# A change to a kernel

A Trainium2 kernel in Tile. Each change is traced through the code before it is run; then its result is given, and at the end why.

## The inputs

From the reference program:

~~~python
D_MODEL = 1024
BATCH = 1
SEQ = 512
DEPTH = 2
GRID_W = 64
CTX_LEN = 256
N_MIXERS = 3
N_HEADS = 16
N_KV_HEADS = 4
HEAD_DIM = 64
Q_PER_KV = N_HEADS // N_KV_HEADS
WINDOW = 128
ATTN_BLOCK = 128
ATTN_SCALE = HEAD_DIM ** -0.5
ROPE_BASE = 10000.0
ROPE_FREQS = HEAD_DIM // 4
CHUNK = 128
GMLP_WIDTH = D_MODEL
GMLP_GROUPS = 8
GMLP_GROUP_DIM = GMLP_WIDTH // GMLP_GROUPS
CONV_WIDTH = 3
N_EXPERTS = 16
N_EXPERT_GROUPS = 4
EXPERTS_PER_GROUP = N_EXPERTS // N_EXPERT_GROUPS
TOP_K = 2
D_EXPERT = 512
MOE_BLOCK = 128
ALPHA = (2 * DEPTH) ** 0.25
BETA = (8 * DEPTH) ** -0.25
LN_EPS = 1e-5
kernel_name = "hybrid_dit_interleaved_moe"
_drawn_inputs = setup_inputs
def setup_inputs(seed: int = 0) -> dict:
    key = jax.random.key(seed)
    keys = jax.random.split(key, 32)
    kgen = (keys[i] for i in range(32))
    D = D_MODEL
    def nrm(shape, scale):
        return jax.random.normal(next(kgen), shape, jnp.float32) * scale
    n_a = len(range(0, DEPTH, N_MIXERS))
    n_b = len(range(1, DEPTH, N_MIXERS))
    n_c = len(range(2, DEPTH, N_MIXERS))
    qkv_width = (N_HEADS + 2 * N_KV_HEADS) * HEAD_DIM
    return {
        "x": nrm((BATCH, SEQ, D), 1.0),
        "c": nrm((BATCH, D), 1.0),
        "ctx": nrm((BATCH, CTX_LEN, D), 1.0),
        "c_ctx": nrm((D,), 1.0),
        "w_mod": nrm((DEPTH, D, 6 * D), 0.5 * D ** -0.5),
        "b_mod": nrm((DEPTH, 6 * D), 0.02),
        "ln1_g": 1.0 + nrm((DEPTH, D), 0.02),
        "ln1_b": nrm((DEPTH, D), 0.02),
        "ln2_g": 1.0 + nrm((DEPTH, D), 0.02),
        "ln2_b": nrm((DEPTH, D), 0.02),
        "router_w": nrm((D, N_EXPERTS), D ** -0.5),
        "router_bias": nrm((N_EXPERTS,), 0.01),
        "moe_w1": nrm((DEPTH, N_EXPERTS, D, D_EXPERT), D ** -0.5),
        "moe_w3": nrm((DEPTH, N_EXPERTS, D, D_EXPERT), D ** -0.5),
        "moe_w2": nrm((DEPTH, N_EXPERTS, D_EXPERT, D), BETA * D_EXPERT ** -0.5),
        "a_w_qkv": nrm((n_a, D, qkv_width), D ** -0.5),
        "a_w_o": nrm((n_a, N_HEADS * HEAD_DIM, D), BETA * (N_HEADS * HEAD_DIM) ** -0.5),
        "a_sink": nrm((n_a, N_HEADS), 0.5),
        "b_w_in": nrm((n_b, D, 2 * GMLP_WIDTH), D ** -0.5),
        "b_b_in": nrm((n_b, 2 * GMLP_WIDTH), 0.02),
        "b_ln_g": 1.0 + nrm((n_b, GMLP_WIDTH), 0.02),
        "b_ln_b": nrm((n_b, GMLP_WIDTH), 0.02),
        "b_w_s": nrm((n_b, GMLP_GROUPS, CHUNK, CHUNK), 0.5 * CHUNK ** -0.5),
        "b_b_s": 1.0 + nrm((n_b, CHUNK, GMLP_GROUPS), 0.02),
        "b_w_out": nrm((n_b, GMLP_WIDTH, D), BETA * GMLP_WIDTH ** -0.5),
        "c_w_in": nrm((n_c, D, 3 * D), D ** -0.5),
        "c_w_conv": nrm((n_c, CONV_WIDTH, D), CONV_WIDTH ** -0.5),
        "c_w_out": nrm((n_c, D, D), BETA * D ** -0.5),
    }
def setup_inputs(seed=0):
    import zlib
    import numpy as np
    out = dict(_drawn_inputs(seed))
    spreads = {}
    factors = {'ctx': 5.907,
     'b_mod': 3.123,
     'a_sink': 64.0,
     'b_b_in': 8.0,
     'b_ln_g': 64.0,
     'b_ln_b': 64.0,
     'b_b_s': 38.935,
     'router_bias': 2.708}
    for name, (base, spread) in spreads.items():
        noise = np.random.default_rng([zlib.crc32(name.encode()), seed]).standard_normal(out[name].shape)
        drawn = base * np.exp(spread * noise) if base else spread * noise
        out[name] = jnp.asarray(drawn.astype(out[name].dtype))
    for name, factor in factors.items():
        out[name] = (out[name] * factor).astype(out[name].dtype)
    return out
~~~

## The kernel

This version passes the check below. Parts that the changes do not touch are left out, as marked.

~~~python
import math
from contextlib import ExitStack, contextmanager
import concourse.bass as bass
import concourse.tile as tile
from concourse import mybir
from concourse._compat import with_exitstack
F32 = mybir.dt.float32
F32R = mybir.dt.float32r
BF = mybir.dt.bfloat16
I32 = mybir.dt.int32
AF = mybir.ActivationFunctionType
OP = mybir.AluOpType
AX = mybir.AxisListType
ALPHA = 4.0 ** 0.25
EPS = 1e-5
D = 1024
T = 512
NT = 4
E = 16
NX = 14
# ... lines 21 to 27 stand in the diff
C_MP, C_MN, C_TRI, C_SEL, C_SELX, C_END = 1072, 1200, 1328, 1456, 1584, 1712
def make_consts():
    import numpy as np
    a = np.zeros((128, C_END), np.float32)
    i = np.arange(128)
    a[:, C_ID:C_ID + 128] = np.eye(128)
    a[:, C_MP:C_MP + 128] = np.where(i[None, :] < i[:, None], NEG, 0.0)
    a[:, C_MN:C_MN + 128] = np.where(i[None, :] > i[:, None], NEG, 0.0)
    tok = np.arange(T)
    fr = np.power(np.float32(10000.0), -np.arange(16, dtype=np.float32) / np.float32(16))
    ar = (tok // 64).astype(np.float32)[:, None] * fr[None, :]
    ac = (tok % 64).astype(np.float32)[:, None] * fr[None, :]
# ... lines 40 to 44 left out
    a[:, C_IOTA:C_IOTA + 128] = i[None, :]
# ... lines 46 to 55 left out
    a[:, C_MISC + 8:C_MISC + 24] = np.where(j < NX, j * 128, ZR + 128 * (j - NX))[None, :]
    return a
@with_exitstack
def hybrid_kernel(ctx: ExitStack, tc: tile.TileContext, A, out, dbg=None, stop=None):
    nc = tc.nc
    dbg = dbg or {}
    V, SC, PE, GP, SP = nc.vector, nc.scalar, nc.tensor, nc.gpsimd, nc.sync
    cst = ctx.enter_context(tc.tile_pool(name="cst", bufs=1))
    S = ctx.enter_context(tc.tile_pool(name="s", bufs=NS))
    XP = ctx.enter_context(tc.tile_pool(name="xp", bufs=6))
    sm = ctx.enter_context(tc.tile_pool(name="sm", bufs=1))
    ps = ctx.enter_context(tc.tile_pool(name="ps", bufs=2, space=bass.MemoryType.PSUM))
    dr = ctx.enter_context(tc.tile_pool(name="dr", bufs=1, space=bass.MemoryType.DRAM))
# ... lines 69 to 73 left out
    def slot(shape, dt=F32, nm="s"):
        return S.tile(shape, dt, name=f"{nm}{nid()}", tag="s")
    def xslot(shape, dt=F32, nm="x"):
        return XP.tile(shape, dt, name=f"{nm}{nid()}", tag="x")
# ... lines 78 to 81 left out
    def uslot(shape, dt=F32, nm="u"):
        return PP[0].tile(shape, dt, name=f"{nm}{nid()}", tag="u")
    def psA():
        return ps.tile([128, 1024], F32, name=f"pa{nid()}", tag="A", bufs=2)
    def psB():
        return ps.tile([128, 512], F32, name=f"pb{nid()}", tag="B", bufs=2)
    def psT(dt=F32):
        return ps.tile([128, 512], dt, name=f"pt{nid()}", tag="T", bufs=2)
    def small(shape, dt=F32, nm="m", bufs=2):
        return sm.tile(shape, dt, name=f"{nm}_{nid()}", tag=nm, bufs=bufs)
    def tt2(shape, dt=F32, nm="t"):
        return sm.tile(shape, dt, name=f"{nm}_{nid()}", tag="t2", bufs=9)
    dump = lambda name, ap: SP.dma_start(dbg[name], ap) if name in dbg else None
    pieces = [("mod", 0, j) for j in range(16)]
    pieces += [("cT", 0), ("cT", 1)] + [("qkv", j) for j in range(4)]
    pieces += [("xT", j) for j in range(4)]
    pieces += [("qkv", j) for j in range(4, 12)]
    for j in range(16, 48):
        pieces += [("mt", 0, j)]
        if j >= 34 and j % 2:
            pieces += [("zero", NX + (j - 34) // 2)]
    pieces += [("mt", 1, j) for j in range(16)]
    pieces += [("wo", j) for j in range(8)]
# ... lines 105 to 115 stand in the diff
    for j in range(4):
        pieces += [("winv", 4 + j)] + [("mt", 1, 24 + 2 * j + i) for i in range(2)]
    pieces += [("ws",)]
    for j in range(8):
        pieces += [("winu", j)] + [("mt", 1, 32 + 2 * j + i) for i in range(2)]
    pieces += [("wout", j) for j in range(8)]
    pieces += moe_pieces(1)
    pos = {p: i for i, p in enumerate(pieces)}
    KSPLIT = ("qkv", "wo", "winv", "winu", "wout")
    raws, pairs, wdma = {}, {}, [None]
    issued, nsplit = [0], [0]
    LS, LR = [4], [8]
    limit = [len(pieces)]
    def issue(n):
        while issued[0] < min(n, limit[0]):
            p = pieces[issued[0]]
            if p[0] == "zero":
                with tc.issue_after(wdma[0].ins):
                    SP.dma_start(ydr[p[1] * 128:(p[1] + 1) * 128, :].rearrange("p (a b) -> p a b", b=128),
                                 zero[:, None, :].to_broadcast([128, D // 128, 128]))
# ... lines 136 to 140 left out
            t = slot([128, 1024], F32, "raw")
# ... lines 142 to 144 left out
    why = "a count of tokens, or of blocks that it bounds"
    def split(src):
        hi = slot([128, 1024], F32R, "wh")
        lo = slot([128, 1024], F32R, "wl")
        SC.copy(hi, src)
# ... lines 150 to 172 left out
    def adv(*p):
        i = pos[p]
        issue(i + 1 + LR[0])
        ensure_split(i + 1 + LS[0])
        issue(i + 1 + LS[0] + LR[0])
    zero = cst.tile([128, 128], F32, name="zero")
    GP.memset(zero, 0.0)
    cc = cst.tile([128, C_KEEP], F32, name="cc")
    SC.dma_start(cc, A["consts"][:, :C_KEEP])
    ct = xslot([128, 1024], F32, "ct")
    SC.dma_start(ct[:, :C_END - C_KEEP], A["consts"][:, C_KEEP:])
    cvec = cst.tile([128, 16], F32, name="cvec")
    SC.dma_start(cvec, A["cvec"])
    bcol = cst.tile([128, 2, 48], F32, name="bcol")
    SC.dma_start(bcol, A["bcol"])
    sinkv = cst.tile([128, 16], F32, name="sinkv")
    SC.dma_start(sinkv, A["sink"].to_broadcast([128, 16]))
    rb = cst.tile([128, 16], F32, name="rb")
    SC.dma_start(rb, A["rbias"].to_broadcast([128, 16]))
    rw = cst.tile([128, 8, 16], F32, name="rw")
    SC.dma_start(rw, A["rw"])
    binu = cst.tile([128, 8], F32, name="binu")
    SC.dma_start(binu, A["binu"])
    binv = []
    gcol = cst.tile([128, 16], F32, name="gcol")
    SC.dma_start(gcol, A["gcol"])
    lncol = cst.tile([128, 2, 4, 8], F32, name="lncol")
    SC.dma_start(lncol, A["lncol"])
    onesf = cst.tile([128, 128], F32, name="onesf")
    GP.memset(onesf, 1.0)
    idf = cc[:, C_ID:C_ID + 128]
    cs = cst.tile([128, 8, 32], F32, name="cs")
    SC.activation(cs[:, :, 0:16], cvec[:, 0:8, None].to_broadcast([128, 8, 16]), AF.Silu)
    SC.activation(cs[:, :, 16:32], cvec[:, 8:16, None].to_broadcast([128, 8, 16]), AF.Silu)
    sel2 = cst.tile([128, 2], F32R, name="sel2")
    V.tensor_copy(sel2[:, 0:1], ct[:, C_SEL - C_KEEP:C_SEL - C_KEEP + 1])
    V.tensor_copy(sel2[:, 1:2], ct[:, C_SELX - C_KEEP:C_SELX - C_KEEP + 1])
    idr = cst.tile([128, 128], F32R, name="idr")
    V.tensor_copy(idr, idf)
    idb = cst.tile([128, 128], BF, name="idb")
    V.tensor_copy(idb, idf)
    mk = cst.tile([128, 2, 128], BF, name="mk")
# ... lines 215 to 222 stand in the diff
    V.memset(onesb, 1.0)
    selr = cst.tile([128, 128], F32R, name="selr")
    V.tensor_copy(selr, ct[:, C_SEL - C_KEEP:C_SEL - C_KEEP + 128])
    nsink = cst.tile([128, 16], F32, name="nsink")
    V.tensor_scalar(nsink, sinkv, -1.0, None, op0=OP.mult)
    aux = cst.tile([128, 4, 4], BF, name="aux")
    GP.memset(aux, 0.0)
    V.tensor_copy(aux[:, :, 0], cc[:, C_MISC:C_MISC + 1].to_broadcast([128, 4]))
    V.tensor_copy(aux[:, :, 1], cc[:, C_MISC + 1:C_MISC + 5])
    GP.memset(aux[:, :, 2], 1.0)
    mdr = dr.tile([8, D], F32, name="mdr")
    hdr = dr.tile([T + 1, D], F32, name="hdr")
    ydr = dr.tile([ZR + 1, D], F32, name="ydr")
    for r in (hdr[T:T + 1, :], ydr[ZR:ZR + 1, :]):
        SC.dma_start(r.rearrange("o (a b) -> (o a) b", b=128), zero[0:8, :])
    mcol = cst.tile([128, 16, 2], F32, name="mcol")
    mv = [cst.tile([128, 48], F32, name=f"mv{l}") for l in range(2)]
    gacc = {}
    def gemv(j):
        w = raw("mod", 0, j)
        if j % 4 == 0:
            gacc[0] = psB()
# ... lines 245 to 249 left out
        adv("mod", 0, j)
# ... lines 251 to 253 left out
        ph = tt2([128, 512], F32R, "gph")
        pl = tt2([128, 512], F32R, "gpl")
        SC.copy(ph, p)
        V.tensor_sub(pl, p, ph.bitcast(F32))
        q = psT()
# ... lines 259 to 264 left out
        V.tensor_tensor(m, q[:, 0:8].rearrange("p (c t) -> p c t", t=2),
                        bcol[:, 0, n * 4:n * 4 + 4, None].to_broadcast([128, 4, 2]), op=OP.add)
        if n >= 2:
            V.tensor_scalar(m, m, 1.0, None, op0=OP.add)
    def gemt(l, j):
        w = raw("mt", l, j)
        if (j % 4 != 3 if l else j % 2):
            V.scalar_tensor_tensor(w, w, 1.0, srow[0], op0=OP.mult, op1=OP.mult, accum_out=mv[l][:, j:j + 1])
        else:
            GP.tensor_mul(w, w, srow[0])
            SC.activation(w, w, AF.Identity, accum_out=mv[l][:, j:j + 1])
        adv("mt", l, j)
# ... lines 277 to 283 left out
        if i >= 2:
            q = psT()
            PE.transpose(q[0:8, 0:128], m, idf)
            r = tt2([8, 128], F32, "gr")
            SC.copy(r, q[0:8, 0:128])
            SC.dma_start(mdr[l * 4 + i - 2].rearrange("(a b) -> a b", b=128), r)
    def load_row(ap, nm="row", alloc=slot):
        t = alloc([128, D], F32, nm)
        SC.dma_start(t, ap.to_broadcast([128, D]))
        return t
    srow = [load_row(A["crow"])]
# ... lines 295 to 299 left out
    def hsplit(src, hi, lo, k, col, n):
        g, b = mcol[:, 8 + k, col:col + 1], mcol[:, k, col:col + 1]
        tmp = tt2([128, 512], F32, "ht")[:, :n]
        V.tensor_scalar(tmp, src, g, b, op0=OP.mult, op1=OP.add)
        SC.activation(hi, src, AF.Identity, bias=b, scale=g)
# ... lines 305 to 308 left out
    for a in range(2):
        cr = raw("cT", a)
        hi, lo = slot([128, 4, 256], F32R, "cTh"), slot([128, 4, 256], F32R, "cTl")
# ... lines 312 to 314 left out
        adv("cT", a)
# ... lines 316 to 335 left out
    def rope(p, t, nh):
        n = nh * 64
        t1 = tt2([128, 512], F32, "rp1")[:, :n]
        t2 = tt2([128, 512], F32, "rp2")[:, :n]
        cosb = cc[:, C_COS + t * 64:C_COS + (t + 1) * 64]
        sinb = cc[:, C_SIN + t * 64:C_SIN + (t + 1) * 64]
        V.tensor_tensor(t1.rearrange("p (h d) -> p h d", d=64), p.rearrange("p (h d) -> p h d", d=64),
                        cosb[:, None, :].to_broadcast([128, nh, 64]), op=OP.mult)
# ... lines 344 to 346 left out
        for b in range(2):
            V.tensor_tensor(tv[:, :, :, b, :], pv[:, :, :, 1 - b, :],
                            sv[:, None, :, b, :].to_broadcast([128, nh, 2, 16]), op=OP.mult)
        V.tensor_add(t1, t1, t2)
        return t1
    kT = [[xslot([128, 2, 512], F32R, "kT") for _ in range(2)] for _ in range(2)]
    kTc = [xslot([128, 4, 256], F32R, "kTc") for _ in range(2)]
    Vt = [slot([128, 3, 256], F32, "Vt") for _ in range(2)]
# ... lines 355 to 359 left out
    def kv_unit(i):
        p = psB()
# ... lines 362 to 365 left out
        else:
            kr = tt2([128, 512], F32, "rp1")[:, :256]
            V.tensor_copy(kr, p[:, 0:256])
        SC.copy(Vt[i // 3][:, i % 3, :], p[:, 256:512])
        kv_ = kr.rearrange("p (g d) -> p g d", d=64)[:, :, None, :].to_broadcast([128, 4, 2, 64])
        kh = tt2([128, 4, 2, 64], F32R, "kh")
        kl = tt2([128, 4, 2, 64], F32R, "kl")
        SC.copy(kh, kv_)
        V.tensor_tensor(kl, kv_, kh.bitcast(F32), op=OP.subtract)
        def tail():
            for s, src in ((0, kh), (1, kl)):
                pt = psT(F32R)
                for g in range(4):
                    PE.transpose(pt[:, g * 128:(g + 1) * 128], src[:, g].rearrange("p a d -> p (a d)"), idr)
                pv = pt.bitcast(F32).rearrange("p (g n) -> p g n", g=4)
                cp = SC.copy if s == 0 else V.tensor_copy
# ... lines 382 to 392 left out
        for _ in range(n):
# ... lines 394 to 396 left out
    def q_unit(c, t):
# ... lines 398 to 408 left out
        def tail():
            for s in range(2):
                pt = psT(F32R)
# ... lines 412 to 426 left out
    def att_unit(t, p, prev):
# ... lines 428 to 433 left out
        sums = small([128, 8], F32, "sums")
        pv = att_pv(*prev) if prev else iter(())
        for j in range(8):
# ... lines 437 to 449 left out
            V.tensor_scalar(P[j], reg, -0.125, nsink[:, p * 8 + j:p * 8 + j + 1], op0=OP.mult, op1=OP.min,
                            accum_out=nm[:, j:j + 1])
# ... lines 452 to 458 left out
        for _ in pv:
            pass
        return P, list(range(lo, hi)) + [4, 5], es
    def att_pv(t, p, P, kbs, es):
# ... lines 463 to 467 left out
        nb = len(kbs)
        late = []
        for i, kb in enumerate(kbs):
            tl = slot([128, 2, 512], F32, "PT")
            for a in range(2):
                pt = psT()
# ... lines 474 to 506 left out
    for _ in att_pv(*prev):
# ... lines 508 to 522 left out
    def rstd_steps(st, w):
# ... lines 524 to 532 left out
        V.scalar_tensor_tensor(nmr, mv[:, 0:1], -1.0, y, op0=OP.mult, op1=OP.mult)
        yield y, nmr
    def newton(v, w):
        y = small([128, 1], F32, w + "ny")
        yi = y.bitcast(I32)
        V.tensor_scalar(yi, v[:, 0:1].bitcast(I32), 1, None, op0=OP.arith_shift_right)
        yield y
        V.tensor_scalar(yi, yi, -1, 0x5F3759DF, op0=OP.mult, op1=OP.add)
        V.tensor_scalar(v[:, 1:2], v[:, 0:1], 0.25, None, op0=OP.mult)
        V.tensor_scalar(v[:, 2:3], v[:, 0:1], 0.0625, None, op0=OP.mult)
        yield y
        u = small([128, 1], F32, w + "nu")
        for i in range(3):
            V.scalar_tensor_tensor(u, y, v[:, i:i + 1], y, op0=OP.mult, op1=OP.mult)
            yield y
            V.scalar_tensor_tensor(y, u, -3.0, y, op0=OP.add, op1=OP.mult)
            yield y
        V.tensor_scalar(y, y, -0.125, None, op0=OP.mult)
        yield y
    def add_norm(add, x, t):
# ... lines 553 to 555 left out
        V.tensor_scalar(nmu, s[:, 0:1], s[:, 1:2], -1.0 / D, op0=OP.add, op1=OP.mult)
        v = small([128, 3], F32, "xv")
        q = small([128, 2], F32, "xq")
        for n in range(2):
            j = tt2([128, 512], F32, "sq")
            SC.activation(j, x[:, n * 512:n * 512 + 512], AF.Square, bias=nmu, accum_out=q[:, n:n + 1])
        V.tensor_scalar(q[:, 0:1], q[:, 0:1], q[:, 1:2], 1.0 / D, op0=OP.add, op1=OP.mult)
# ... lines 563 to 569 left out
    def in_order(*engines):
# ... lines 571 to 573 left out
        before = {}
        for i in traced[n:]:
            for e in engines:
# ... lines 577 to 581 left out
    RT = {}
    def ln1_rows(l):
        ga = load_row(mdr[l * 4:l * 4 + 1, :], alloc=uslot)
        G = load_row(mdr[l * 4 + 2:l * 4 + 3, :], alloc=uslot)
        B = load_row(mdr[l * 4 + 1:l * 4 + 2, :], alloc=uslot)
        g1 = load_row(A["ln1_g"][l:l + 1, :], alloc=uslot)
        b1 = load_row(A["ln1_b"][l:l + 1, :], alloc=uslot)
        t = uslot([128, D], F32, "row")
        GP.tensor_mul(t, G, b1)
        GP.tensor_add(B, B, t)
        V.tensor_mul(G, G, g1)
        SC.mul(g1, g1, ALPHA)
        SC.mul(b1, b1, ALPHA)
# ... lines 595 to 600 left out
        V.tensor_tensor(rwg, rw, gc[:, :, None].to_broadcast([128, 8, 16]), op=OP.mult)
        p = psT()
        for k in range(8):
            PE.matmul(p[:, 0:16], onesf, rwg[:, k, :], start=(k == 0), stop=(k == 7))
        q = psT()
        for k in range(8):
            PE.matmul(q[:, 0:16], bc[:, k:k + 1].to_broadcast([128, 128]), rw[:, k, :], start=(k == 0), stop=(k == 7))
        R = {}
# ... lines 609 to 612 left out
        V.tensor_copy(R["be"], q[:, 0:16])
        R["sel"] = small([128, 4, 16], BF, "Rsel", 1)
        R["key"] = small([128, 4, 16], F32, "Rkey", 1)
        R["gw"] = small([128, 4, 16], F32, "Rgw", 1)
        R["gi"] = small([128, E], I32, "Rgi", 1)
        R["gc"], R["bc"] = gc, bc
        RT[l] = R
# ... lines 620 to 631 left out
    def residual(p, x, n, ga, st):
        ns = slice(n * 512, n * 512 + 512)
        tmp = tt2([128, 512], F32, "oz")
        V.tensor_mul(tmp, p, ga[:, ns])
        V.scalar_tensor_tensor(x[:, ns], x[:, ns], ALPHA, tmp, op0=OP.mult, op1=OP.add)
        V.bn_stats(st, x[:, ns])
    def logits(l, n, t, x, lg):
        pt = psT()
        for k in range(4):
            PE.transpose(pt[:, k * 128:(k + 1) * 128], x[:, n * 512 + k * 128:n * 512 + (k + 1) * 128], idf)
        zt = tt2([128, 512], F32, "zt")
        SC.copy(zt, pt)
        yield
        for k in range(4):
            PE.matmul(lg[:, t * 16:(t + 1) * 16], zt[:, k * 128:(k + 1) * 128], RT[l]["rwg"][:, n * 4 + k, :],
                      start=(t + n + k == 0), stop=(n + k == 4), skip_group_check=True)
    def experts_of(l, s, t):
        R = RT[l]
        pair = cc[:, C_PAIR:C_PAIR + 16].rearrange("p (a b) -> p a b", a=4)
# ... lines 651 to 653 left out
        def order(v, n, r, a, b):
            vj = v[:, :, None, :].to_broadcast([128, n, 4, 4])
            vi = v[:, :, :, None].to_broadcast([128, n, 4, 4])
            V.tensor_tensor(a, vj, vi, op=OP.is_equal)
            V.tensor_tensor(b, vj, vi, op=OP.is_gt)
            yield
            V.tensor_tensor(a, a, pair[:, None, :, :].to_broadcast([128, n, 4, 4]), op=OP.mult)
# ... lines 661 to 663 left out
            V.tensor_reduce(r, a, axis=AX.X, op=OP.add)
# ... lines 665 to 669 left out
        V.scalar_tensor_tensor(w2, rank, 1.5, ss, op0=OP.is_lt, op1=OP.mult)
        yield
        gs = small([128, 1, 4], F32, "rgs")
        V.tensor_reduce(gs[:, 0, :], w2, axis=AX.X, op=OP.add)
# ... lines 674 to 676 left out
        V.tensor_scalar(rg, rg, 0.5, None, op0=OP.is_lt)
        yield
        V.scalar_tensor_tensor(R["sel"][:, t, :].rearrange("p (g e) -> p g e", g=4), rank, 1.5,
                               rg[:, 0, :, None].to_broadcast([128, 4, 4]), op0=OP.is_lt, op1=OP.mult)
        yield
    def count(l, t):
        R = RT[l]
        if t == 0:
            R["pp"] = psB()
            R["oh"] = tt2([128, 4, 128], F32, "oh0")
# ... lines 687 to 689 left out
            PE.matmul(o, onesb, R["sel"][:, a, :], start=False, stop=(a == t - 1), skip_group_check=True)
    def places(l, t):
        R = RT[l]
        key = R["key"][:, t, :]
        V.scalar_tensor_tensor(key, R["pp"][:, t * 16:(t + 1) * 16], 1.0, R["sel"][:, t, :], op0=OP.add, op1=OP.mult)
        yield
        V.tensor_scalar(key, key, -1.0, None, op0=OP.add)
        yield
        R["fV"] = V.tensor_scalar(R["oh"][:, t, :], cc[:, C_IOTA:C_IOTA + 128], key[:, 0:1], None, op0=OP.is_equal)
        yield
    def plan(l):
        R = RT[l]
# ... lines 702 to 708 stand in the diff
        for lim in (256.5, 384.5):
            V.scalar_tensor_tensor(nb, pp, lim, nb, op0=OP.is_gt, op1=OP.add)
        cum = small([128, 16], F32, "pcu", 1)
        q = tt2([128, 16, 16], F32, "pq")
        V.tensor_tensor(q, cc[:, C_T16:C_T16 + 256].rearrange("p (a b) -> p a b", a=16),
                        nb[:, None, :].to_broadcast([128, 16, 16]), op=OP.mult)
        V.tensor_reduce(cum, q, axis=AX.X, op=OP.add)
# ... lines 716 to 721 stand in the diff
            V.tensor_scalar(t1, cum, 128.0, -128.0, op0=OP.mult, op1=OP.add)
            V.tensor_sub(t1, t1, base)
            key = R["key"]
            Q = small([128, 4, 16], F32, "pQ", 1)
            V.tensor_scalar(Q, key, 127.5, None, op0=OP.is_gt)
            V.tensor_tensor(Q, Q, t1[:, None, :].to_broadcast([128, 4, 16]), op=OP.mult)
            V.tensor_tensor(Q, Q, base[:, None, :].to_broadcast([128, 4, 16]), op=OP.add)
            V.tensor_add(Q, Q, key)
            V.scalar_tensor_tensor(Q, Q, 4096.0, R["sel"], op0=OP.add, op1=OP.mult)
            ab = small([128, 2, 4], F32, "pab", 1)
            V.tensor_reduce(ab[:, 0, :], Q, axis=AX.X, op=OP.max)
            V.tensor_reduce(ab[:, 1, :], Q, axis=AX.X, op=OP.add)
            V.tensor_sub(ab[:, 1, :], ab[:, 1, :], ab[:, 0, :])
            is_a = R["isa"] = small([128, 4, 16], F32, "pia", 1)
            V.tensor_tensor(is_a, Q, ab[:, 0, :, None].to_broadcast([128, 4, 16]), op=OP.is_equal)
            R["row"] = small([128, 2, 4], I32, "prow", 1)
            V.tensor_scalar(R["row"], ab, -4096.0, float(ZR), op0=OP.add, op1=OP.min)
        def gates():
            s, g, is_a = R["s"], R["gw"], R["isa"]
            den = small([128, 4], F32, "rdn", 1)
            V.tensor_mul(g, s, R["sel"])
            V.tensor_reduce(den, g, axis=AX.X, op=OP.add)
            V.reciprocal(den, den)
            V.tensor_tensor(g, g, den[:, :, None].to_broadcast([128, 4, 16]), op=OP.mult)
            R["g"] = small([128, 2, 4], F32, "pg", 1)
            V.tensor_mul(is_a, is_a, g)
            V.tensor_reduce(R["g"][:, 0, :], is_a, axis=AX.X, op=OP.add)
            V.tensor_sub(is_a, g, is_a)
            V.tensor_reduce(R["g"][:, 1, :], is_a, axis=AX.X, op=OP.add)
        return rows, gates
    def slots(l, cols, gi):
        n = len(cols)
        p = psT()
        for i, k in enumerate(cols):
            for t in range(4):
                oh = small([128, 128], BF, "oh", 6)
                V.tensor_scalar(oh, iotab, k[:, t:t + 1], None, op0=OP.is_equal)
                PE.matmul(p[:, i * 4:i * 4 + 4], oh, aux[:, t, :], start=(i == 0 and t == 0), stop=(t == 3),
# ... lines 760 to 764 left out
        V.scalar_tensor_tensor(ix, r[:, :, 1], 128.0, r[:, :, 0], op0=OP.mult, op1=OP.add)
        V.tensor_scalar(iv, r[:, :, 2], -float(T), float(T), op0=OP.mult, op1=OP.add)
        V.tensor_add(gi, ix, iv)
    def first_slots(l, i0, i1):
        slots(l, [RT[l]["key"][:, :, e] for e in range(i0, i1)], RT[l]["gi"][:, i0:i1])
    last = [None]
    def gather(gi, xg=None):
        if xg is None:
            xg = uslot([128, D], F32, "xg")
        last[0] = GP.indirect_dma_start(out=xg, out_offset=None, in_=hdr,
                                        in_offset=bass.IndirectOffsetOnAxis(ap=gi, axis=0),
                                        bounds_check=T, oob_is_err=False)
        return xg
    def to_xT(xg, xt=None):
        xt = xt or uslot([128, 8, 128], F32, "xt")
        for a in range(2):
            pt = psT()
            for k in range(4):
                c = (a * 4 + k) * 128
                PE.transpose(pt[:, k * 128:(k + 1) * 128], xg[:, c:c + 128], idf)
            (SC.copy, V.tensor_copy)[a](xt[:, a * 4:a * 4 + 4, :].rearrange("p k n -> p (k n)"), pt)
        return xt
    def pick(l, t, x):
        R = RT[l]
        if t == 0:
            R["xp"] = psA()
        for c in range(8):
            PE.matmul(R["xp"][:, c * 128:(c + 1) * 128], x[:, c * 128:(c + 1) * 128], R["oh"][:, t, :],
                      start=(t == 0 and c % 4 == 0), stop=(t == 3), skip_group_check=True)
    def first_xT(l):
        R = RT[l]
        xt = uslot([128, 8, 128], F32, "xt")
        for c in range(8):
            p = R["xp"][:, c * 128:(c + 1) * 128]
            g, b = R["gc"][:, c:c + 1], R["bc"][:, c:c + 1]
            if c % 2:
                V.tensor_scalar(xt[:, c, :], p, g, b, op0=OP.mult, op1=OP.add)
            else:
                SC.activation(xt[:, c, :], p, AF.Identity, bias=b, scale=g)
        return xt
    def gemm1_half(p, xt, l, i, h):
        for k in range(8):
            w = raw("moe", l, i, k)
            for a in range(2):
                PE.matmul(p[a * 64:a * 64 + 64, h * 512:h * 512 + 512], xt[:, k, h * 64:h * 64 + 64],
                          w[:, a * 512:a * 512 + 512], start=(k == 0), stop=(k == 7), skip_group_check=True)
    def half_zero(p, i=512):
        V.memset(p[:, i:i + 512], 0.0)
        return p
    def glu(p):
        s = tt2([128, 2, 256], F32, "si")
        pv = p.rearrange("p (h a n) -> p h a n", h=2, a=2)
        SC.activation(s, pv[:, :, 0, :], AF.Silu)
        V.tensor_mul(s, s, pv[:, :, 1, :])
        return s.rearrange("p h n -> p (h n)")
    def to_hT(s, ht=None):
        pt = psT()
        for k in range(4):
            PE.transpose(pt[:, k * 128:(k + 1) * 128], s[:, k * 128:(k + 1) * 128], idf)
        if ht is None:
            ht = tt2([128, 512], F32, "hh")
        SC.copy(ht, pt)
        return ht
    def gemm2_half(py, ht, l, i, h):
        for k in range(4):
            w = raw("moe", l, i, 8 + k)
            c = h * 256 + k % 2 * 128 + k // 2 * 64
# ... lines 832 to 887 stand in the diff
        first_slots(l, 1, 2)
# ... lines 889 to 900 stand in the diff
            V.tensor_scalar(k, R["key"][:, :, i], -128.0 * j, None, op0=OP.add)
# ... lines 902 to 949 stand in the diff
            with tc.If(n[i] > 64):
                gemm1_half(p, xt, l, i, 1)
            adv("moe", l, i, 7)
            return glu(p)
        def second(i, ht):
            py = [psB(), half_zero(psB(), 0)]
# ... lines 956 to 971 stand in the diff
            s = first(i, xt)
            if i == 0:
                first_slots(l, 2, 5)
                rows()
            elif i in (2, 5):
                first_slots(l, *((5, 9) if i == 2 else (9, 16)))
            elif i == 4:
# ... lines 979 to 1016 stand in the diff
        for j in range(8):
            hl(name, j)
        LS[0], LR[0] = 0, 8
        s = small([128, 4, 16], F32, "rs", 1)
        lg = psB()[:, 0:64]
        st = small([128, 4, 2, 6], F32, "ast", 1)
        R = RT[l]
        def to_h(t):
            h = uslot([128, D], F32, "h")
            GP.tensor_mul(h, X[t], G)
            GP.tensor_add(h, h, B)
            GP.dma_start(hdr[t * 128:(t + 1) * 128, :], h)
# ... lines 1029 to 1039 left out
        for t in range(4):
            p = psA()[:, 0:512]
            done(out_mm(name, 0, lh, t, p))
            residual(p, X[t], 0, ga, st[:, t, 0, :])
            done(logits(l, 0, t, X[t], lg))
        adv(name, 3)
        R["s"] = s
        none = lambda: iter(())
        with in_order(PE, V, SC):
            for t in range(6):
                a, b = t - 1, t - 2
                if 0 <= a < 4:
                    residual(p, X[a], 1, ga, st[:, a, 1, :])
                    lt = logits(l, 1, a, X[a], lg)
# ... lines 1054 to 1057 left out
                if t < 4:
                    p = psA()[:, 0:512]
                    mm = out_mm(name, 1, lh, t, p)
                elif t == 4:
                    mm = (pick(l, i, X[i]) for i in range(1))
# ... lines 1063 to 1067 left out
                r = done(rstd_steps(st[:, a], "a") if 0 <= a < 4 else none(),
                         places(l, b - 1) if 0 < b and t < 5 else none(),
                         experts_of(l, s[:, b, :], b) if b >= 0 else none())
                done(lt)
                if 0 <= a < 4:
                    rstd, nmr = r
                    u = small([128, 16], F32, "ru")
                    V.scalar_tensor_tensor(u, R["se"], nmr, R["be"], op0=OP.mult, op1=OP.add)
                    V.scalar_tensor_tensor(u, lg[:, a * 16:(a + 1) * 16], rstd, u, op0=OP.mult, op1=OP.add)
                    SC.activation(s[:, a, :], u, AF.Sigmoid)
                    R["fA"] = SC.activation(X[a], X[a], AF.Identity, bias=nmr, scale=rstd)
                    to_h(a)
                done(mm)
                if t == 4:
                    pick(l, 1, X[1])
                    count(l, 2)
                    done(places(l, 2))
                    pick(l, 2, X[2])
            count(l, 3)
            done(places(l, 3))
            pick(l, 3, X[3])
        adv(name, 7)
        def rest(t0, t1):
            for t in range(t0, t1):
                GP.tensor_mul(X[t], X[t], g1)
                GP.tensor_add(X[t], X[t], b1)
                dump(f"x{2 * l + 1}_{t}", X[t])
        return rest
    X0 = [xslot([128, D], F32, "x") for _ in range(4)]
# ... lines 1097 to 1100 left out
    add = moe(0, rest, X0)
    issue(pos["winv", 3] + 1)
    binv.append(load_row(A["binv"], alloc=uslot))
    X = X0
    srow[0] = load_row(A["crow"], alloc=xslot)
    SC.activation(srow[0], srow[0], AF.Silu)
    lg2 = load_row(A["ln2_g"][0:1, :], alloc=uslot)
    lb2 = load_row(A["ln2_b"][0:1, :], alloc=uslot)
# ... lines 1109 to 1115 left out
    gT = [(slot([128, 2, 512], F32R, "gh"), slot([128, 2, 512], F32R, "gl")) for _ in range(4)]
    gk = {k: (gT[k // 2][0][:, k % 2, :], gT[k // 2][1][:, k % 2, :]) for k in range(8)}
    vv = [slot([128, D], F32, "v") for t in range(4)]
    def pre(t):
        x = X[t]
        rstd, nmr = add_norm(add, x, t)
        SC.activation(x, x, AF.Identity, bias=nmr, scale=rstd)
        ts = slice(t * 128, (t + 1) * 128)
        for a in range(2):
            pt = psT()
            for k in range(4):
                c = (a * 4 + k) * 128
                PE.transpose(pt[:, k * 128:(k + 1) * 128], x[:, c:c + 128], idf)
            tmp = tt2([128, 512], F32, "ht")
            for k in range(4):
                kk = a * 4 + k
                V.tensor_scalar(tmp[:, k * 128:(k + 1) * 128], pt[:, k * 128:(k + 1) * 128], gc[:, kk:kk + 1],
                                bc[:, kk:kk + 1], op0=OP.mult, op1=OP.add)
            for b in range(2):
                hi, lo = gT[a * 2 + b]
                tv = tmp[:, b * 256:(b + 1) * 256].rearrange("p (k n) -> p k n", k=2)
                SC.copy(hi[:, :, ts], tv)
                V.tensor_sub(lo[:, :, ts], tv, hi[:, :, ts].bitcast(F32))
        GP.tensor_mul(x, x, lg2)
        GP.tensor_add(x, x, lb2)
        dump(f"x2_{t}", x)
    def vhalf(t, n, p):
        ns = slice(n * 512, n * 512 + 512)
        v = vv[t][:, ns]
        V.tensor_add(v, p, binv[0][:, ns])
# ... lines 1146 to 1149 left out
        SC.activation(v, v, AF.Identity, bias=nmr, scale=rstd)
    for t in range(4):
        pre(t)
    for t in range(4):
        p = psB()
# ... lines 1155 to 1159 left out
    pv = [p[:, a:a + 512] for p in (psA(), psA()) for a in (0, 512)]
    for j in range(4):
# ... lines 1162 to 1170 left out
        adv("winv", 4 + j)
# ... lines 1172 to 1177 left out
    bsr = load_row(A["bs"], alloc=uslot)
    wsr = raw("ws")
    p = psA()
    for n in range(2):
        PE.matmul(p[:, n * 512:n * 512 + 512], onesf, wsr[:, n * 512:n * 512 + 512], start=True, stop=True)
    bs = uslot([128, D], F32, "bs")
    for f in range(8):
        fs = slice(f * 128, f * 128 + 128)
        V.scalar_tensor_tensor(bs[:, fs], p[:, fs], gcol[:, 8 + f:9 + f], bsr[:, fs], op0=OP.mult, op1=OP.add)
# ... lines 1187 to 1202 left out
    pend = None
    for f in range(8):
# ... lines 1205 to 1215 left out
        SC.activation(uT, p, AF.Gelu_apprx_tanh, bias=binu[:, f:f + 1])
        if pend:
            spatial(*pend)
        pend = (f, uT)
# ... lines 1220 to 1222 left out
    add = moe(1, rest, X)
# ... lines 1224 to 1228 left out
        SC.activation(x, x, AF.Identity, bias=nmr, scale=rstd)
# ... lines 1230 to 1232 left out
def host_arrays(inputs):
# ... lines 1234 to 1257 left out
    moe = np.empty((2, E, 12, 128, 1024), np.float32)
# ... lines 1259 to 1286 left out
~~~

## The check

Each version is built for the chip and then run in the instruction-level simulator with its race detector on. The run must end, and the outputs must be finite and agree with the reference within bounds. A version can fail by a data race, a semaphore race, a deadlock, NaN or inf, wrong values, a read of memory that it has not written, or a refusal by the build. The simulator fills memory that was never written with NaN and refuses most reads of bytes that still belong to an earlier tile. Tile gives a tile its slot at its first write; tiles of one tag take their slots in the order in which the code first writes them, while other ready work may be reordered; a deadlock over slots is found when the kernel is built. The race detector takes semaphore waits and drains, with what follows from them, as order. Queue order serves between TensorE's matmuls and transposes, except in the row-tile case below; on another engine it does not order a compute instruction's write after an earlier compute instruction's read, whatever the distance. It also counts as data races, when nothing orders them, two engines on one PSUM bank and 32-partition quadrant, reads included; two matmuls from different row tiles of one tiling mode into one bank and quadrant; and two Pool instructions in which different Q7 cores both read or both write the same 16 partitions, the cores being counted from each operand's start partition. A wait on an engine's compute instruction covers its earlier compute instructions. Most reads of SBUF or PSUM bytes last written under another tensor's name are refused, padding included.

## Change 1, to the kernel above

~~~diff
--- before.py
+++ after.py
@@ -21,7 +21,7 @@
 NEG = -1.0e30
 MD = 2
 PRE = 4
-MLR = 13
+MLR = 7
 ZR = 21 * 128
 NS, NP, NU = 28, 12, 8
 C_ID, C_COS, C_SIN, C_T16, C_PAIR, C_MISC, C_IOTA, C_KEEP = 0, 128, 384, 640, 896, 912, 944, 1072
@@ -105,11 +105,11 @@
     def moe_pieces(l):
         r = []
         for i in range(E):
-            if i >= NX:
+            r += [("moe", l, i, j) for j in range(8)]
+            if 1 < i <= NX:
                 r += [("moe", l, i - 1, j) for j in range(8, 12)]
-            r += [("moe", l, i, j) for j in range(8)]
-            if 0 < i < NX:
-                r += [("moe", l, i - 1, j) for j in range(8, 12)]
+            if i in (0, NX):
+                r += [("moe", l, i, j) for j in range(8, 12)]
         return r + [("moe", l, E - 1, j) for j in range(8, 12)]
     pieces += moe_pieces(0)
     pieces += [("winv", j) for j in range(4)] + [("mt", 1, j) for j in range(16, 24)]
@@ -215,8 +215,6 @@
     V.tensor_copy(mk.rearrange("p a b -> p (a b)"), ct[:, C_MP - C_KEEP:C_MP - C_KEEP + 256])
     iotab = cst.tile([128, 128], BF, name="iotab")
     V.tensor_copy(iotab, cc[:, C_IOTA:C_IOTA + 128])
-    iotah = cst.tile([128, 2, 64], BF, name="iotah")
-    V.tensor_copy(iotah, cc[:, None, C_IOTA:C_IOTA + 64].to_broadcast([128, 2, 64]))
     trib = cst.tile([128, 128], BF, name="trib")
     V.tensor_copy(trib, ct[:, C_TRI - C_KEEP:C_TRI - C_KEEP + 128])
     onesb = cst.tile([128, 128], BF, name="onesb")
@@ -702,7 +700,7 @@
         pp = psB()[:, :16]
         for t in range(4):
             PE.matmul(pp, onesb, R["sel"][:, t, :], start=(t == 0), stop=(t == 3))
-        R["int"] = small([128, 4, 16], I32, "pint", 1)
+        R["int"] = small([128, 5, 16], I32, "pint", 1)
         V.tensor_copy(R["int"][:, 0, :], pp)
         nb = small([128, 16], F32, "pnb", 1)
         V.tensor_scalar(nb, pp, 128.5, None, op0=OP.is_gt)
@@ -716,6 +714,8 @@
         V.tensor_scalar(cum, cum, float(NX), None, op0=OP.add)
         for j in range(3):
             V.tensor_scalar(R["int"][:, 1 + j, :], cum, float(j), None, op0=OP.add)
+        V.tensor_copy(R["int"][:, 4, NX - 1:NX], nb[:, NX - 1:NX])
+        V.tensor_add(R["int"][:, 4, :NX - 1], nb[:, :NX - 1], nb[:, 1:NX])
         def rows():
             base = cc[:, C_MISC + 8:C_MISC + 24]
             t1 = small([128, 16], F32, "pt1", 1)
@@ -832,56 +832,55 @@
             for a in range(2):
                 PE.matmul(py[h][a * 64:a * 64 + 64, :], ht[:, c:c + 64], w[:, a * 512:a * 512 + 512],
                           start=(k == 0), stop=(k == 3), skip_group_check=True)
-    def evacuate(py, ys):
+    def evacuate(py, ys, gf):
         for h in range(2):
-            SC.copy(ys[:, h * 512:h * 512 + 512], py[h])
+            V.tensor_mul(ys[:, h * 512:h * 512 + 512], py[h], gf)
     def store(rows, ys, q):
         for a in range(2):
             q.dma_start(rows[:, a * 512:a * 512 + 512].rearrange("(h p) n -> p h n", h=2),
                         ys[a * 64:a * 64 + 64, :].rearrange("p (h n) -> p h n", h=2))
-    def slots_by_tokens(o, places):
-        pt = psT(BF)
+    def slots_by_tokens(l, i, h, o):
+        R = RT[l]
+        k = small([128, 4], F32, "ok")
+        V.tensor_scalar(k, R["key"][:, :, i], -64.0 * h, None, op0=OP.add)
+        oh = tt2([128, 4, 2, 64], F32, "oh")
+        pt = psT()
         for t in range(4):
-            oh = small([128, 128], BF, "oh", 6)
-            V.tensor_scalar(oh, iotah.rearrange("p a b -> p (a b)"), places[:, t:t + 1], None, op0=OP.is_equal)
-            PE.transpose(pt[:, t * 128:(t + 1) * 128], oh, idb)
+            V.tensor_scalar(oh[:, t], cc[:, None, C_IOTA:C_IOTA + 64].to_broadcast([128, 2, 64]), k[:, t:t + 1],
+                            R["gw"][:, t, i:i + 1], op0=OP.is_equal, op1=OP.mult)
+            PE.transpose(pt[:, t * 128:(t + 1) * 128], oh[:, t].rearrange("p a n -> p (a n)"), idf)
         SC.copy(o, pt)
     def last_slots(l):
         R = RT[l]
         R["oT"] = slot([128, 2, 512], F32, "oT")
         for b in range(2):
-            slots_by_tokens(R["oT"][:, b, :], R["key"][:, :, NX + b])
-    def scaled(y, py, gf):
-        for a in range(2):
-            V.tensor_mul(y[a * 64:a * 64 + 64, :], py[a * 64:a * 64 + 64, :], gf[a * 64:a * 64 + 64, a * 512:a * 512 + 512])
-    def spread(l, i, x, t, y, oT, sums=(None, None)):
+            slots_by_tokens(l, NX + b, 0, R["oT"][:, b, :])
+    def spread(x, t, parts, sums=(None, None)):
         p = psA()
-        for a in range(2):
-            PE.matmul(p[:, a * 512:a * 512 + 512], oT[a * 64:a * 64 + 64, t * 128:(t + 1) * 128],
-                      y[a * 64:a * 64 + 64, :], start=True, stop=True)
+        for n, (y, oT) in enumerate(parts):
+            for a in range(2):
+                PE.matmul(p[:, a * 512:a * 512 + 512], oT[a * 64:a * 64 + 64, t * 128:(t + 1) * 128],
+                          y[a * 64:a * 64 + 64, :], start=(n == 0), stop=(n == len(parts) - 1))
         for a in range(2):
             ns = slice(a * 512, a * 512 + 512)
-            V.scalar_tensor_tensor(x[:, ns], p[:, ns], RT[l]["gw"][:, t, i:i + 1], x[:, ns], op0=OP.mult, op1=OP.add,
-                                   accum_out=sums[a])
-    def collect(l):
+            V.scalar_tensor_tensor(x[:, ns], p[:, ns], 1.0, x[:, ns], op0=OP.mult, op1=OP.add, accum_out=sums[a])
+    def collect(l, t):
         R = RT[l]
-        R["y"] = {}
-        for t in range(4):
-            for a in (1, 0):
-                R["y"][t, a] = (uslot if a else slot)([128, D], F32, "y")
-                GP.indirect_dma_start(out=R["y"][t, a], out_offset=None, in_=ydr,
-                                      in_offset=bass.IndirectOffsetOnAxis(ap=R["row"][:, a, t:t + 1], axis=0),
-                                      bounds_check=ZR, oob_is_err=False)
-    def combine(l, t, x, gf):
+        for a in (1, 0):
+            R["y"][t, a] = uslot([128, D], F32, "y")
+            GP.indirect_dma_start(out=R["y"][t, a], out_offset=None, in_=ydr,
+                                  in_offset=bass.IndirectOffsetOnAxis(ap=R["row"][:, a, t:t + 1], axis=0),
+                                  bounds_check=ZR, oob_is_err=False)
+    def combine(l, t, x):
         R = RT[l]
-        a, b = R["y"][t, 0], R["y"][t, 1]
-        SC.mul(b, b, R["g"][:, 1, t:t + 1])
-        V.scalar_tensor_tensor(a, a, R["g"][:, 0, t:t + 1], b, op0=OP.mult, op1=OP.add)
-        V.tensor_mul(a, a, gf)
-        V.tensor_add(x, x, a)
+        for a in (1, 0):
+            V.scalar_tensor_tensor(x, R["y"][t, a], R["g"][:, a, t:t + 1], x, op0=OP.mult, op1=OP.add)
     def moe(l, rest, X):
         R = RT[l]
-        gf = load_row(mdr[l * 4 + 3:l * 4 + 4, :], alloc=xslot)
+        gf = xslot([128, 512], F32, "gf")
+        for a in range(2):
+            SC.dma_start(gf[a * 64:a * 64 + 64, :],
+                         mdr[l * 4 + 3:l * 4 + 4, a * 512:a * 512 + 512].to_broadcast([64, 512]))
         LR[0] = MLR
         xt = first_xT(l)
         rows, gates = plan(l)
@@ -889,12 +888,13 @@
         xo = xslot([128, D], F32, "xo")
         xe = uslot([128, 8, 128], F32, "xe")
         ye = uslot([128, D], F32, "ye")
-        he = [slot([128, 2, 512], F32, "he") for _ in range(2)]
-        he = [he[0][:, 0, :], he[0][:, 1, :], he[1][:, 0, :]]
         n = {}
+        def load(q, i, top):
+            return nc.values_load(R["int"][0:1, q, i:i + 1], engines=[getattr(mybir.EngineType, e) for e in
+                                  ("PE", "DVE", "Activation", "Pool")], min_val=0, max_val=top,
+                                  skip_runtime_bounds_check_because=why)
         def tokens(i):
-            n[i] = nc.values_load(R["int"][0:1, 0, i:i + 1], engines=[getattr(mybir.EngineType, e) for e in
-                                  ("PE", "DVE", "Activation", "Pool")], min_val=0, max_val=T,
+            n[i] = nc.values_load(R["int"][0:1, 0, i:i + 1], engines=[mybir.EngineType.PE], min_val=0, max_val=T,
                                   skip_runtime_bounds_check_because=why)
         def other_rows(i, j):
             k = small([128, 4], F32, "ok")
@@ -902,48 +902,49 @@
             gi = small([128, 1], I32, "ogi")
             slots(l, [k], gi)
             gather(gi, xo)
-        def others_ahead(i):
-            with tc.If(n[i] > 128):
-                other_rows(i, 1)
-        def others1(i, j=1):
-            with tc.If(n[i] > 128 * j):
-                to_xT(xo, xe)
-                if j < 3:
-                    with tc.If(n[i] > 128 * (j + 1)):
-                        other_rows(i, j + 1)
-                p = half_zero(psA())
-                gemm1_half(p, xe, l, i, 0)
-                with tc.If(n[i] > 128 * j + 64):
-                    gemm1_half(p, xe, l, i, 1)
-                to_hT(glu(p), he[j - 1])
-                if j < 3:
-                    others1(i, j + 1)
-        def others2(i, j=1):
-            with tc.If(n[i] > 128 * j):
+        def others(i):
+            with tc.If(load(4, i, 6) > 0):
+                m = load(0, i, T)
+                with tc.If(m > 128):
+                    other(i, 1, m)
+                if i + 1 < NX:
+                    with tc.If(load(0, i + 1, T) > 128):
+                        other_rows(i + 1, 1)
+        def other(i, j, m):
+            to_xT(xo, xe)
+            if j < 3:
+                with tc.If(m > 128 * (j + 1)):
+                    other_rows(i, j + 1)
+            p = half_zero(psA())
+            gemm1_half(p, xe, l, i, 0)
+            with tc.If(m > 128 * j + 64):
+                gemm1_half(p, xe, l, i, 1)
+            ht = to_hT(glu(p))
+            if i < NX:
                 q = nc.values_load(R["int"][0:1, j, i:i + 1], engines=[mybir.EngineType.Pool], min_val=NX,
                                    max_val=NX + 6, skip_runtime_bounds_check_because=why)
-                py = [psB(), half_zero(psB(), 0)]
-                gemm2_half(py, he[j - 1], l, i, 0)
-                with tc.If(n[i] > 128 * j + 64):
-                    gemm2_half(py, he[j - 1], l, i, 1)
-                evacuate(py, ye)
+                p = half_zero(psA())
+                py = [p[:, 0:512], p[:, 512:]]
+                gemm2_half(py, ht, l, i, 0)
+                with tc.If(m > 128 * j + 64):
+                    gemm2_half(py, ht, l, i, 1)
+                evacuate(py, ye, gf)
                 store(ydr[0:ZR].rearrange("(b p) n -> b p n", p=128)[bass.ds(q, 1)].rearrange("o p n -> (o p) n"),
                       ye, GP)
-                if j < 3:
-                    others2(i, j + 1)
+            else:
+                last_half(i, 2 * j, ht)
+                with tc.If(m > 128 * j + 64):
+                    last_half(i, 2 * j + 1, ht)
+            if j < 3:
+                with tc.If(m > 128 * (j + 1)):
+                    other(i, j + 1, m)
         def last_half(i, h, ht):
-            with tc.If(n[i] > 64 * h):
-                py = [psB()] * 2
-                gemm2_half(py, ht[h // 2], l, i, h % 2)
-                scaled(ye[:, 0:512], py[0], gf)
-                k = small([128, 4], F32, "ok")
-                V.tensor_scalar(k, R["key"][:, :, i], -64.0 * h, None, op0=OP.add)
-                oT = tt2([128, 512], F32, "oTe")
-                slots_by_tokens(oT, k)
-                for t in range(4):
-                    spread(l, i, X[t], t, ye[:, 0:512], oT)
-                if h < 7:
-                    last_half(i, h + 1, ht)
+            py = [psA()[:, 0:512]] * 2
+            gemm2_half(py, ht, l, i, h % 2)
+            V.tensor_mul(ye[:, 0:512], py[0], gf)
+            slots_by_tokens(l, i, h, ye[:, 512:])
+            for t in range(4):
+                spread(X[t], t, [(ye[:, 0:512], ye[:, 512:])])
         def first(i, xt):
             p = half_zero(psA())
             gemm1_half(p, xt, l, i, 0)
@@ -956,16 +957,20 @@
             gemm2_half(py, ht, l, i, 0)
             with tc.If(n[i] > 64):
                 gemm2_half(py, ht, l, i, 1)
+            others(i)
             ys = uslot([128, D], F32, "ys")
-            evacuate(py, ys)
+            evacuate(py, ys, gf)
             store(ydr[i * 128:(i + 1) * 128], ys, SC)
-            others2(i)
             adv("moe", l, i, 11)
-        tokens(0)
-        others_ahead(0)
+        with tc.If(load(0, 0, T) > 128):
+            other_rows(0, 1)
         pend = None
-        for i in range(NX):
-            xg = gather(R["gi"][:, i + 1:i + 2])
+        y = {}
+        R["y"] = {}
+        for i in range(E):
+            tokens(i)
+            if i + 1 < E:
+                xg = gather(R["gi"][:, i + 1:i + 2])
             if i < 2:
                 with tc.issue_after(last[0].ins):
                     rest(2 * i, 2 * i + 2)
@@ -979,38 +984,34 @@
                 gates()
             elif i == 7:
                 last_slots(l)
-            xt = to_xT(xg)
+            if i + 1 < E:
+                xt = to_xT(xg)
             if pend:
                 second(*pend)
-            pend = (i, to_hT(s))
-            others1(i)
-            tokens(i + 1)
-            others_ahead(i + 1)
-        second(*pend)
-        xg = gather(R["gi"][:, E - 1:E])
-        collect(l)
-        for i in (NX, NX + 1):
-            s = first(i, xt)
             if i == NX:
-                xt = to_xT(xg)
-            else:
                 for t in range(4):
-                    combine(l, t, X[t], gf)
-                for t in range(4):
-                    add(X[t], t)
+                    collect(l, t)
+                    combine(l, t, X[t])
             ht = to_hT(s)
-            others1(i)
-            if i == NX:
-                tokens(i + 1)
-                others_ahead(i + 1)
-            py = [psB()]
-            gemm2_half(py, ht, l, i, 0)
-            adv("moe", l, i, 11)
-            y = tt2([128, 512], F32, "yl")
-            scaled(y, py[0], gf)
-            last_half(i, 1, [ht] + he)
-            def add(x, t, sums=(None, None), i=i, y=y):
-                spread(l, i, x, t, y, R["oT"][:, i - NX, :], sums)
+            pend = (i, ht)
+            if i == 0:
+                second(*pend)
+                pend = None
+            if i >= NX:
+                pend = None
+                py = [psB()]
+                gemm2_half(py, ht, l, i, 0)
+                y[i] = tt2([128, 512], F32, "yl")
+                V.tensor_mul(y[i], py[0], gf)
+                m = load(0, i, T)
+                with tc.If(m > 64):
+                    last_half(i, 1, ht)
+                    with tc.If(m > 128):
+                        other_rows(i, 1)
+                        other(i, 1, m)
+                adv("moe", l, i, 11)
+        def add(x, t, sums=(None, None)):
+            spread(x, t, [(y[i], R["oT"][:, i - NX, :]) for i in (NX, NX + 1)], sums)
         return add
     def mix_out(l, name, X, lh):
         ga, g1, b1, G, B = ln1_rows(l)
~~~

### Trace

1. Hunks in order.
- `MLR` 13 to 7: raw pieces issued ahead, tag "s", `NS` = 28.
- `moe_pieces`: a new order of the weight pieces.
- `iotah` removed.
- `plan`: `R["int"]` grows to 5 rows; row 4 takes nb[i]+nb[i+1].
- `evacuate` multiplies by `gf`. `slots_by_tokens` builds F32 weighted one-hots (t2 tile, `psT()`). `spread` sums several parts in PSUM. `collect` and `combine` go per token block, with `uslot`.
- `gf` is [128,512]; `he` is gone; new `load`; `tokens` on PE only.
- `others1/2` become `others`/`other`; `last_half` uses tag A and `ye`.
- `second` calls `others` before `evacuate`; the main loop runs over 16 experts; `add` sums both last experts.

2. Does the piece order match use? i=0 lists (0,0..7),(0,8..11); the loop runs first(0), second(0). i=1 lists (1,0..7) only, and `pend` was None, so no second. i=2 lists (2,0..7),(1,8..11); the loop runs first(2), second(1). i=14: (14,0..7),(13,8..11),(14,8..11); the loop runs first(14), second(13), then the gemm2 of 14. i=15: eight, then four. All agree.

3. Slots of tag "s". `others(i)` rereads pieces (i,0..7) after first(i+1) has called `adv`, which issues up to index pos(i+1,7)+7. For a middle i, from (i,0): 8 of i, 4 of (i-1,8..11), 8 of i+1, then 7 more, namely (i,8..11) and (i+2,0..2). That is 27 tiles. `oT` is taken at i=7 and stays, making 28, exactly `NS`.
At i=7 itself the span starts at (6,0): again 27, plus oT = 28. At i=14 the span from (13,0) is 8+4+8+7 = 27, plus oT = 28. For i=1 it is 8+8+7 = 23. `adv("moe", l, i, 11)` is traced after `others(i)`, when (i,0..7) can be free. `he` and the slot-allocated "y" no longer take places. The first `srow`, a slot tile, has its last gemt before moe(0). With `MLR` one larger the sum would be 29, and unless some of these tiles were freed in time that would close a cycle; 7 fits.

4. PSUM tags. In `second`, both B tiles are live while `others(i)` runs. Does anything inside take B? `to_xT`, `to_hT`, `slots` and `slots_by_tokens` take T; `other` takes `psA()` for gemm1, and after `glu` a second `psA()`; `last_half` and `spread` take A. No B tile is requested, and A tiles are read before the next but one. For i ≥ NX only `py = [psB()]` is live.

5. PSUM contents. In `other`, `p = half_zero(psA())` zeroes the second bank, and `gemm2_half` at h=0 writes all 128 partitions of the first bank (a=0 and a=1, 64 each). At m ≤ 128j+64 the second bank reads zeros. `last_half` reads only columns 0:512, fully written. Nothing unwritten is evacuated.

6. Row tiles in `spread`: lhsT starts at partition 0 or 64, K=64. Part n=0 writes bank 0 from row tile 0 and bank 1 from row tile 64; part n=1 the same. Each bank sees a single row tile. `start=(n == 0)` clears only that bank's bits, as the Trainium skill's PSUM page describes the zero region, so the other bank's sum survives. Part 1 accumulates.

7. Layout of `gf`: `py[h][a*64:...]` holds output columns a*512.. for 64 places. `gf[a*64:a*64+64]` is loaded from mdr columns a*512..+512. So `V.tensor_mul(ys[:, h*512:...], py[h], gf)` pairs the right columns. One PSUM input, one SBUF input, both starting at partition 0: legal on VectorE.

8. Algebra. Old: (g0·a + g1·b)·gf added to x. New: ydr holds gf·y, and `combine` adds each times its g. The padding row ZR stays zero, since `ydr[ZR:ZR+1]` is filled from `zero`. For the last two experts, gw moves from the final scalar into the one-hot. Is gw final by then? `gates()` runs at i==4, `last_slots` at i==7. Yes.

9. `slots_by_tokens`: oh[:,t] is [128,2,64]; iota broadcast equals k, times gw; two F32 pointer scalars share a dtype. The transpose gives partition a*64+place, column token, in F32 with `idf` and an F32 PSUM tile. At h=0 and key=-1 there is no match. At h=3, key 200 gives 8. `cc` keeps iota because C_IOTA+64 = 1008 < 1072. Consistent with `spread`'s slices.

10. `R["int"][:, 4]`: columns 0..12 come from the add, 13 from the copy. Reads are `load(4, i, 6)` for i = 0..13 only, as `second` never gets 14 or 15. The largest value is 3+3 = 6. Could a gather be skipped? Expert i+1 needs rows only if nb[i+1] > 0, which makes row 4 of i positive. Expert 0 is gathered before the loop; 14 and 15 inline. `xo` is read by `to_xT` before the next `other_rows`; blocks 2 and 3 are gathered under matching conditions.

11. Is a PE-only n[i] enough? It guards `gemm1_half` and `gemm2_half` inside first/second, which issue only matmuls in the printed body; `raw`'s remaining lines are left out. All mixed-engine blocks use `load` with four engines, and their DMAs come from Pool. No SP instruction is printed inside.

12. Tag u, 8 slots. At i=0: g1, b1, xe, ye, xt0, xg1, xt1, ys0 is eight at most, and xt0 is free after first(0). At i=14: xe, ye, xt15, plus two y per t. Tag x: four X, xo, gf = 6. Tag t2, 9: y14, y15, ht, si, oh and the inner pair stay under nine. y14 and y15 are both held until `add`, where little else is live.

13. First slots: gather of gi[i+1] at i=4 reads 5, written at i==2; at i=8 it reads 9, written at i==5. `last[0]` at i<2 is the unconditional xg gather, outside any If. `collect` follows second(13), whose stores to ydr are traced first, so the accesses are tracked in order.

14. After moe(0) the smaller LR may still stand while winv pieces are consumed; `issue(pos["winv", 3] + 1)` covers the first four. The lines that set LS and LR there are left out, and nothing printed shows a piece missed.

15. Weighing: no fault followed to a failure. The riskiest new access is the late reread of gemm1 weights in `others(i)`, whose span in step 3 comes to 28, exactly `NS`. Remaining doubt lies with the PE-only If and the left-out issue lines. The forecast is a pass.

Verdict before the run: it passes the check (chance of passing: 84 in 100).

### Result

The version deadlocked.

~~~text
DeadlockException: Deadlock detected!
Tile row2120_11562 (needed by I-11563, InstDMACopy from kernel.py::290) is waiting for a slot of tag 'x' of pool 'xp' (bufs=6); all of that tag's slots are held by gf728_3375, x599_2710, x600_2711, x601_2712, x602_2713, xo743_3428.
Tile raw2115_11552 (needed by I-11553, InstDMACopy from kernel.py::142) is waiting for a slot of tag 's' of pool 's' (bufs=28); all of that tag's slots are held by oT1301_6627, raw1748_9441, raw1749_9443, raw1750_9445, raw1809_9840, raw1810_9842, raw1811_9844, raw1812_9846, raw1817_9878, raw1822_9907, raw1823_9909, raw1824_9911, raw1873_10273, raw1874_10275, raw1875_10277, raw1876_10279, raw1993_10904, raw1994_10906, raw1995_10908, raw1996_10910, raw1998_10931, raw1999_10952, raw2000_10954, raw2001_10956, raw2002_10958, raw2003_10960, raw2004_10962, raw2005_10964.
Tile oh_1891_10358 (needed by I-10345, BassTileConditionalBlock from kernel.py::1007) is waiting for a slot of tag 't2' of pool 'sm' (bufs=9); only 2 of that tag's slots are held (by hh_1886_10326, yl_1888_10337), but this control-flow block can't start until as many are free as its body uses.
If the tiles on a line above must be live at the same time, raise bufs= for their tag or give some of them another tag.
  line 1284, in kernel: with tile.TileContext(nc, schedule_with_timeline_sim=True) as tc:
~~~

## Trying a fix

The block at line 1007, expert 14's `with tc.If(m > 64)`, needs `t2` slots while only hh_1886 and yl_1888 hold any: the block reads the first, `add` needs the second. Its body names thirteen t2 tiles: one `oh` in `last_half(i, 1, ht)`, then `si`, `hh` and two `oh` for each of j = 1..3. It apparently demands that count up to bufs=9, so seven free never suffice. The change brought in `oh = tt2(...)` and a fresh `ht` per level. The 28 slots of `s` (oT and raw tiles of experts 14 and 15 and early `winv`) and those of gf and xo on the `x` line wait behind it. At expert 15 both `yl` and one `hh` leave six. `xe` is idle after each gemm1, so its halves can serve `oh` and `ht`.

~~~diff
--- before.py
+++ after.py
@@ -840,9 +840,8 @@
             q.dma_start(rows[:, a * 512:a * 512 + 512].rearrange("(h p) n -> p h n", h=2),
                         ys[a * 64:a * 64 + 64, :].rearrange("p (h n) -> p h n", h=2))
-    def slots_by_tokens(l, i, h, o):
+    def slots_by_tokens(l, i, h, o, oh):
         R = RT[l]
         k = small([128, 4], F32, "ok")
         V.tensor_scalar(k, R["key"][:, :, i], -64.0 * h, None, op0=OP.add)
-        oh = tt2([128, 4, 2, 64], F32, "oh")
         pt = psT()
         for t in range(4):
@@ -855,5 +854,5 @@
         R["oT"] = slot([128, 2, 512], F32, "oT")
         for b in range(2):
-            slots_by_tokens(l, NX + b, 0, R["oT"][:, b, :])
+            slots_by_tokens(l, NX + b, 0, R["oT"][:, b, :], tt2([128, 4, 2, 64], F32, "oh"))
     def spread(x, t, parts, sums=(None, None)):
         p = psA()
@@ -920,5 +919,5 @@
             with tc.If(m > 128 * j + 64):
                 gemm1_half(p, xe, l, i, 1)
-            ht = to_hT(glu(p))
+            ht = to_hT(glu(p), xe[:, 4:8, :].rearrange("p k n -> p (k n)"))
             if i < NX:
                 q = nc.values_load(R["int"][0:1, j, i:i + 1], engines=[mybir.EngineType.Pool], min_val=NX,
@@ -943,5 +942,5 @@
             gemm2_half(py, ht, l, i, h % 2)
             V.tensor_mul(ye[:, 0:512], py[0], gf)
-            slots_by_tokens(l, i, h, ye[:, 512:])
+            slots_by_tokens(l, i, h, ye[:, 512:], xe[:, 0:4, :].rearrange("p t (a n) -> p t a n", a=2))
             for t in range(4):
                 spread(X[t], t, [(ye[:, 0:512], ye[:, 512:])])
~~~

The block's printed t2 tiles fall from thirteen to three `si`, so it fits beside two held tiles at expert 14 and three at expert 15. `xe` is read by gemm1 before either half is rewritten, and the next `to_xT` follows the last reader; Tile orders these accesses. No space is added. The risk is a second fault that the deadlock hid, in the late weight rereads or in the PE-only blocks; a pass remains likelier. Chance of passing: 82 in 100.

The patched version passed the check.

The run confirms that the shortage of 't2' is gone and that no later fault shows in the check; the patched version was not run on a chip. The patch cures the fault for the check. It gives up an overlap: one-hots and hidden rows rotate through the single `xe`, so the next `to_xT` or one-hot waits for their readers. Moving `oh` alone would leave 3 × 2 = 6 tiles, the exact fit at expert 15; neither move was tested alone. Which pieces the raw tiles hold rests partly on left-out lines.

## Why change 1 failed

The deciding rule comes from the message: a control-flow block starts only when as many slots of a tag are free as its body uses. How it counts is inferred. A plain sum without a cap is ruled out, since the starting kernel built although `last_half` makes 7 × 4 = 28 tiles of tag "oh" under one If with `bufs` 6. Before the change, one `oTe` per `last_half`, h = 1 to 7, just fitted beside two held tiles; one-hots used tag "oh" and hidden rows `he`.

On a chip. The build stops while the instructions are being ordered, so no program exists and nothing reaches a chip.

The trace in hindsight. Step 12 failed. It said "y14, y15, ht, si, oh and the inner pair stay under nine", counting tiles live at one moment and never unrolling the recursion. The printed code shows two `last_half` calls per `other` and recursion while `j < 3`, so the sum could be made before the run. The starting kernel's chain, ending at `if h < 7`, was a warning, since its seven `oTe` used exactly what two held tiles leave. The block rule itself became explicit only in the message.

Step 1 noticed that the one-hot came from 't2', and step 8 that the weight had moved into it, but neither carried this to a tag total.

The message lists 27 raw tiles plus `oT` because all 28 slots of 's' are taken at the deadlock; that does not test step 3's sum for the rereads. Its remark that one more `MLR` "would close a cycle" was never traced and is not run; the patched version passes with `MLR` and `NS` as the change left them. Step 15 named the late reread of weights, whose span it put at all of 's', as the riskiest access, while the fault lay in 't2'. For the middle blocks the same count gives 3 × 2 = 6 tiles beside one held in the printed code, the next expert's `si`, which `to_hT(s)` reads after `second`; that fits.

To carry over. When a change moves recursive or nested work under one `tc.If`, unroll it, add up every tile of each tag that the whole body makes, and do not rely on the peak of live tiles. As a cautious budget for the block's start, keep the smaller of that sum and `bufs` at no more than `bufs` minus the tiles held outside, that is, those written before the block and read in it or after it; for a body that makes `bufs` tiles or more, this budget leaves nothing of the tag held outside.
